# A change to a kernel

A Trainium2 kernel in Tile. Each change is traced through the code before it is run; then its result is given, and at the end why.

## The inputs

From the reference program:

~~~python
D_MODEL = 1024
BATCH = 1
SEQ = 512
DEPTH = 2
POOL_GROUPS = 4
POOL_GROUP_DIM = D_MODEL // 16
POOL_WIDTH = POOL_GROUPS * POOL_GROUP_DIM
POOL_WINDOWS = (2, 4, 8, 16)
MLA_HEADS = 8
MLA_NOPE_DIM = D_MODEL // 16
MLA_ROPE_DIM = D_MODEL // 32
MLA_V_DIM = D_MODEL // 16
MLA_Q_RANK = 3 * D_MODEL // 8
MLA_KV_RANK = D_MODEL // 4
MLA_QK_DIM = MLA_NOPE_DIM + MLA_ROPE_DIM
MLA_WIDTH = MLA_HEADS * MLA_V_DIM
ROPE_THETA = 10000.0
Q_BLOCK = 128
LRU_WIDTH = D_MODEL // 4
LRU_HEADS = 4
LRU_HEAD_DIM = LRU_WIDTH // LRU_HEADS
CONV_WIDTH = 4
LRU_C = 8.0
N_BRANCH = 3
D_FF = 4 * D_MODEL
EPS = 1e-6
IN_POOL_END = POOL_WIDTH
IN_Q_END = IN_POOL_END + MLA_Q_RANK
IN_KV_END = IN_Q_END + MLA_KV_RANK + MLA_ROPE_DIM
IN_LRU_END = IN_KV_END + LRU_WIDTH
IN_COLS = IN_LRU_END + N_BRANCH * D_MODEL
kernel_name = "hybrid_pool_mla_rglru_gated"
~~~

The reference program's inputs, by name, type and shape:

~~~text
x: float32 [1, 512, 1024]
g_mix: float32 [2, 1024]
w_in: float32 [2, 1024, 4256]
w_pool_grp: float32 [2, 4, 64, 64]
pool_scale: float32 [2, 256]
w_pool_proj: float32 [2, 256, 1024]
g_q: float32 [2, 384]
w_q_up: float32 [2, 384, 768]
g_kv: float32 [2, 256]
w_kv_up: float32 [2, 256, 1024]
w_mla_o: float32 [2, 512, 1024]
conv_w: float32 [2, 4, 256]
conv_b: float32 [2, 256]
w_lru_a: float32 [2, 4, 64, 64]
b_lru_a: float32 [2, 256]
w_lru_x: float32 [2, 4, 64, 64]
b_lru_x: float32 [2, 256]
lru_lambda: float32 [2, 256]
w_lru_proj: float32 [2, 256, 1024]
b_gate: float32 [2, 3072]
w_out: float32 [2, 1024, 1024]
g_ffn: float32 [2, 1024]
w_ff1: float32 [2, 1024, 4096]
w_ff2: float32 [2, 4096, 1024]
g_final: float32 [1024]
~~~

## The kernel

This version passes the check below.

~~~python
from contextlib import ExitStack
import numpy as np
import concourse.bass as bass
import concourse.tile as tile
from concourse import mybir
from concourse._compat import with_exitstack
F32 = mybir.dt.float32
F32R = mybir.dt.float32r
AF = mybir.ActivationFunctionType
ALU = mybir.AluOpType
PSUM = bass.MemoryType.PSUM
P = 128
D = 1024
S = 512
L = 2
KB = D // P
NH = 8
NOPE = 64
ROPE = 32
DV = 64
QR = 384
KVR = 256
LRU = 256
POOL = 256
FF = 4096
EPS = 1e-6
ROPE_THETA = 10000.0
QK_SCALE = float((NOPE + ROPE) ** -0.5)
NEG = -1.0e30
HALVES = 2
FB = FF // P // HALVES
C_CKV, C_KR, C_QL, C_LRU, C_POOL = 0, 2, 3, 6, 8
C_K, C_V, C_SMALL, C_Q, C_MIX = 10, 11, 12, 13, 17
C_OUT = C_MIX + 4 * KB
C_FF = C_OUT + KB
FF_STEP = FB + 2 * KB
NCH = C_FF + HALVES * FF_STEP
V_GMIX, V_GQ, V_GKV, V_PSC, V_CW, V_CB = 0, 8, 11, 13, 15, 23
V_BA, V_BX, V_BG, V_LAM, V_GFF = 25, 27, 29, 53, 55
NV = 63
NVEC = L * NV + KB
K_CSE, K_CSO, K_MASK, K_ID, K_ONE, K_ROT, K_CNT, K_INV = 0, 512, 1024, 1536, 1664, 1792, 1920, 1952
NCONST = 1954
@with_exitstack
def trunk(ctx: ExitStack, tc, x_in, wts, vecs, consts, out):
    nc = tc.nc
    pool = lambda name, bufs=1, **kw: ctx.enter_context(tc.tile_pool(name=name, bufs=bufs, **kw))
    const = pool("const")
    xpool = pool("xpool")
    xsp = pool("xsp")
    wpool = pool("wpool")
    tmpp = pool("tmpp")
    ps = pool("ps", space=PSUM)
    def f(ap):
        return ap.bitcast(F32)
    cst = const.tile([P, NCONST], F32, name="cst")
    vec = const.tile([P, NVEC], F32, name="vec")
    x = xpool.tile([P, KB, S], F32, name="x")
    cse, cso = cst[:, K_CSE:K_CSE + S], cst[:, K_CSO:K_CSO + S]
    mask = cst[:, K_MASK:K_MASK + S]
    ident = cst[:, K_ID:K_ID + P]
    ones = const.tile([P, P], F32R, name="ones")
    rot = const.tile([P, P], F32R, name="rot")
    epst = const.tile([P, 1], F32, name="epst")
    hb = const.tile([P, L, 28], F32, name="hb")
    sp4 = const.tile([P, L, 2], F32, name="sp4")
    nsp4 = const.tile([P, L, 2], F32, name="nsp4")
    def vcol(l, c, n=1):
        return vec[:, l * NV + c:l * NV + c + n]
    def acc(name, tag="acc", bufs=3):
        return ps.tile([P, S], F32, tag=tag, bufs=bufs, name=name)
    def tmp(name, dt=F32):
        return tmpp.tile([P, S], dt, tag="tmp", bufs=6, name=name)
    def matmuls(dst, terms):
        n = len(terms)
        for i, (a, b) in enumerate(terms):
            nc.tensor.matmul(dst, lhsT=a, rhs=b, start=(i == 0), stop=(i == n - 1))
    def three(ah, al, bh, bl):
        return [(ah, bh), (ah, bl), (al, bh)]
    loaded = {}
    def load(l, c, cols=1024, off=0):
        raw = wpool.tile([P, 1024], F32, tag="raw", bufs=3, name=f"raw{l}_{c}")
        nc.sync.dma_start(raw[:, :cols], wts[l, c, :, off:off + cols])
        return raw
    def chunk(l, c, cols=1024, off=0):
        raw = loaded.pop((l, c), None)
        if raw is None:
            raw = load(l, c, cols, off)
        hi = wpool.tile([P, 1024], F32R, tag="whi", bufs=2, name=f"whi{l}_{c}")
        lo = wpool.tile([P, 1024], F32R, tag="wlo", bufs=2, name=f"wlo{l}_{c}")
        nc.scalar.copy(hi[:, :cols], raw[:, :cols])
        nc.vector.tensor_tensor(lo[:, :cols], raw[:, :cols], f(hi[:, :cols]), op=ALU.subtract)
        return hi, lo
    def blk(t, k):
        return t[:, k * P:(k + 1) * P]
    def dense(dst, w, acts, off=0):
        terms = []
        for k, (h, lo_) in enumerate(acts):
            terms += three(blk(w[0], off + k), blk(w[1], off + k), h, lo_)
        matmuls(dst, terms)
    def split(src, hi, lo, scale=None):
        if scale is None:
            nc.scalar.copy(hi, src)
            nc.vector.tensor_tensor(lo, src, f(hi), op=ALU.subtract)
        else:
            nc.scalar.activation(hi, src, AF.Copy, scale=scale)
            nc.vector.scalar_tensor_tensor(lo, src, scale, f(hi), op0=ALU.mult, op1=ALU.subtract)
    def sumsq(blocks, name):
        s = tmpp.tile([P, S], F32, tag="ssq", bufs=2, name=f"ssq{name}")
        for i, b in enumerate(blocks):
            if i == 0:
                nc.scalar.activation(s, b, AF.Square)
            else:
                q = tmp(f"sq{name}{i}")
                nc.scalar.activation(q, b, AF.Square)
                nc.gpsimd.tensor_tensor(s, s, q, op=ALU.add)
        return s
    def rsqrt_mean(s, n, dst, name):
        h, lo = tmp(f"nh{name}", F32R), tmp(f"nl{name}", F32R)
        split(s, h, lo)
        tot = acc(f"tot{name}", "o", 1)
        matmuls(tot, [(ones, h), (ones, lo)])
        y, t = tmp(f"ny{name}"), tmp(f"nt{name}")
        nc.scalar.activation(y, tot, AF.Abs_reciprocal_sqrt, bias=epst, scale=1.0 / n)
        nc.scalar.activation(t, y, AF.Square)
        nc.vector.scalar_tensor_tensor(t, tot, n * EPS, t, op0=ALU.add, op1=ALU.mult)
        nc.vector.tensor_scalar(t, t, -0.5 / n, 1.5, op0=ALU.mult, op1=ALU.add)
        nc.vector.tensor_tensor(dst, y, t, op=ALU.mult)
    def sumsq_x(name):
        return sumsq([x[:, k, :] for k in range(KB)], name)
    def norm_x(name, r, s):
        rsqrt_mean(s, D, r, name)
    def rstd_tile(name):
        return tmpp.tile([P, S], F32, tag="rstd", bufs=2, name=f"rstd{name}")
    def gained(l, col, name):
        res = []
        for k in range(KB):
            h = xsp.tile([P, S], F32R, tag="xh", bufs=KB, name=f"xh{name}{k}")
            lo = xsp.tile([P, S], F32R, tag="xl", bufs=KB, name=f"xl{name}{k}")
            split(x[:, k, :], h, lo, vcol(l, col + k))
            res.append((h, lo))
        return res
    def setup():
        nc.scalar.dma_start(vec, vecs)
        nc.sync.dma_start(x[:, 0, :], x_in[0])
        loaded[0, 0] = load(0, 0)
        for k in range(1, KB):
            nc.sync.dma_start(x[:, k, :], x_in[k])
        loaded[0, 1] = load(0, 1)
        nc.sync.dma_start(cst, consts)
        nc.vector.memset(epst, EPS)
        nc.vector.memset(f(ones), 1.0)
    def setup_late():
        nc.vector.tensor_copy(rot, cst[:, K_ROT:K_ROT + P])
    def setup_vectors():
        for l in range(L):
            nc.vector.tensor_scalar(hb[:, l, :], vcol(l, V_BA, 28), 0.5, None, op0=ALU.mult)
        lam = const.tile([P, L, 2], F32, name="lam")
        for l in range(L):
            nc.vector.tensor_copy(lam[:, l, :], vcol(l, V_LAM, 2))
        z = const.tile([P, L, 2], F32, name="z")
        r = const.tile([P, L, 2], F32, name="r")
        s2 = const.tile([P, L, 2], F32, name="s2")
        pl = const.tile([P, L, 2], F32, name="pl")
        nc.scalar.activation(z, lam, AF.Abs)
        nc.scalar.activation(z, z, AF.Exp, scale=-1.0)
        nc.vector.tensor_scalar(r, z, 2.0, None, op0=ALU.add)
        nc.vector.reciprocal(r, r)
        nc.vector.tensor_tensor(z, z, r, op=ALU.mult)
        nc.vector.tensor_tensor(s2, z, z, op=ALU.mult)
        nc.vector.tensor_scalar(pl, s2, 1.0 / 15.0, 1.0 / 13.0, op0=ALU.mult, op1=ALU.add)
        for d in (11.0, 9.0, 7.0, 5.0, 3.0, 1.0):
            nc.vector.tensor_tensor(pl, pl, s2, op=ALU.mult)
            nc.vector.tensor_scalar(pl, pl, 1.0 / d, None, op0=ALU.add)
        nc.vector.tensor_tensor(pl, pl, z, op=ALU.mult)
        nc.vector.tensor_scalar(lam, lam, -1.0, 0.0, op0=ALU.mult, op1=ALU.max)
        nc.vector.tensor_scalar(pl, pl, 8.0, None, op0=ALU.mult)
        nc.vector.scalar_tensor_tensor(sp4, lam, 4.0, pl, op0=ALU.mult, op1=ALU.add)
        nc.vector.tensor_scalar(nsp4, sp4, -1.0, None, op0=ALU.mult)
    def mixer(l, mix, rstd, ssq, xs):
        ot = [tuple(mix.tile([P, S], F32R, tag="ot", bufs=8, name=f"ot{l}_{p}{c}") for c in "hl") for p in range(4)]
        ly = [tuple(mix.tile([P, S], F32R, tag="ly", bufs=4, name=f"ly{l}_{b}{c}") for c in "hl") for b in range(2)]
        py = [tuple(mix.tile([P, S], F32R, tag="py", bufs=4, name=f"py{l}_{b}{c}") for c in "hl") for b in range(2)]
        with ExitStack() as st:
            at = st.enter_context(tc.tile_pool(name=f"at{l}", bufs=1))
            def project(c):
                a = acc(f"in{l}_{c}")
                dense(a, chunk(l, c), xs)
                return a
            def scaled(a, dst):
                nc.vector.tensor_tensor(dst, a, rstd, op=ALU.mult)
            def latent_in(a, tag, b):
                z = at.tile([P, S], F32, tag="z", bufs=7, name=f"z{tag}{l}_{b}")
                scaled(a, z)
                return z
            def latent_norm(zs, gcol, width, tag):
                n = len(zs)
                r = tmp(f"r{tag}{l}")
                rsqrt_mean(sumsq(zs, f"{tag}{l}"), width, r, f"{tag}{l}")
                res = []
                for b in range(n):
                    h = at.tile([P, S], F32R, tag=tag, bufs=2 * n, name=f"{tag}h{l}_{b}")
                    lo = at.tile([P, S], F32R, tag=tag, bufs=2 * n, name=f"{tag}l{l}_{b}")
                    nc.vector.tensor_tensor(zs[b], zs[b], r, op=ALU.mult)
                    split(zs[b], h, lo, vcol(l, gcol + b))
                    res.append((h, lo))
                return res
            a0, a1 = project(C_CKV), project(C_CKV + 1)
            norm_x(f"m{l}", rstd, ssq)
            if l == 0:
                setup_late()
                setup_vectors()
            zc = [latent_in(a0, "ckv", 0), latent_in(a1, "ckv", 1)]
            kra = project(C_KR)
            kr = tmp(f"kr{l}")
            scaled(kra, kr)
            zq = [latent_in(project(C_QL), "ql", 0)]
            ckv = latent_norm(zc, V_GKV, KVR, "ckv")
            nc.vector.tensor_tensor(kr, kr, cso, op=ALU.mult)
            krh, krl = tmp(f"krh{l}", F32R), tmp(f"krl{l}", F32R)
            split(kr, krh, krl)
            zq.append(latent_in(project(C_QL + 1), "ql", 1))
            kt = [tuple(at.tile([P, S], F32R, name=f"kt{l}_{e}{c}") for c in "hl") for e in range(2)]
            nope = [slice(0, 64), slice(64, 128)]
            rope = [slice(64, 128), slice(0, 64)]
            kra = acc(f"kra{l}", "o", 1)
            matmuls(kra, [(rot, krh), (rot, krl)])
            for e in range(2):
                r = rope[e]
                split(kra[r], kt[e][0][r], kt[e][1][r])
            zq.append(latent_in(project(C_QL + 2), "ql", 2))
            def lru_tile(name, dt=F32):
                return at.tile([P, S], dt, tag="v", bufs=8, name=name)
            def lru_in(b):
                z = at.tile([P, S + 8], F32, tag="e", bufs=5, name=f"lz{l}_{b}")
                nc.vector.memset(z[:, 0:8], 0.0)
                scaled(project(C_LRU + b), z[:, 8:])
                u = at.tile([P, S], F32, tag="z", bufs=7, name=f"lu{l}_{b}")
                cw = lambda j: vcol(l, V_CW + 2 * j + b)
                nc.vector.tensor_scalar(u, z[:, 8:8 + S], cw(3), vcol(l, V_CB + b), op0=ALU.mult, op1=ALU.add)
                for j in (2, 1, 0):
                    o = 8 - (3 - j)
                    nc.vector.scalar_tensor_tensor(u, z[:, o:o + S], cw(j), u, op0=ALU.mult, op1=ALU.add)
                return u
            def lru(b, u):
                uh, ul = tmp(f"uh{l}_{b}", F32R), tmp(f"ul{l}_{b}", F32R)
                split(u, uh, ul)
                ra, rx = acc(f"ra{l}_{b}", "s", 2), acc(f"rx{l}_{b}", "s", 2)
                dense(ra, small, [(uh, ul)], b)
                dense(rx, small, [(uh, ul)], 2 + b)
                tr, ti = lru_tile(f"tr{l}_{b}"), lru_tile(f"ti{l}_{b}")
                nc.scalar.activation(tr, ra, AF.Tanh, bias=hb[:, l, b:b + 1], scale=0.5)
                nc.scalar.activation(ti, rx, AF.Tanh, bias=hb[:, l, 2 + b:3 + b], scale=0.5)
                av, th = lru_tile(f"av{l}_{b}"), lru_tile(f"th{l}_{b}")
                sc, ns = sp4[:, l, b:b + 1], nsp4[:, l, b:b + 1]
                nc.scalar.activation(av, tr, AF.Exp, bias=ns, scale=ns)
                nc.scalar.activation(th, tr, AF.Tanh, bias=sc, scale=sc)
                nc.vector.tensor_scalar(tr, th, 1.0, None, op0=ALU.add)
                nc.vector.reciprocal(tr, tr)
                nc.vector.tensor_tensor(th, th, tr, op=ALU.mult)
                nc.scalar.activation(th, th, AF.Sqrt, scale=0.5)
                nc.vector.scalar_tensor_tensor(ti, ti, 1.0, u, op0=ALU.add, op1=ALU.mult)
                nc.vector.tensor_tensor(th, th, ti, op=ALU.mult)
                nc.vector.tensor_tensor_scan(u, av, th, 0.0, op0=ALU.mult, op1=ALU.add)
                split(u, *ly[b])
            def pool_in(b):
                z = at.tile([P, S + 8], F32, tag="e", bufs=5, name=f"pz{l}_{b}")
                nc.gpsimd.memset(z[:, 0:8], 0.0)
                scaled(project(C_POOL + b), z[:, 8:])
                wins = (1, 2) if b == 0 else (1, 2, 4, 8)
                cur = z
                for n, w in enumerate(wins):
                    part = slice(64, 128) if n == len(wins) - 1 else slice(0, 128)
                    nxt = at.tile([P, S + 8], F32, tag="e", bufs=5, name=f"win{l}_{b}{n}")
                    if n < len(wins) - 1:
                        nc.gpsimd.memset(nxt[:, 0:8], 0.0)
                    else:
                        nc.gpsimd.tensor_copy(nxt[0:64, 8:], cur[0:64, 8:])
                    nc.gpsimd.tensor_tensor(nxt[part, 8:], cur[part, 8:], cur[part, 8 - w:8 - w + S], op=ALU.add)
                    cur = nxt
                cnt = cst[:, K_CNT + 16 * b:K_CNT + 16 * b + 16]
                nc.gpsimd.tensor_tensor(cur[:, 8:24], cur[:, 8:24], cnt, op=ALU.mult)
                m = tmp(f"pm{l}_{b}")
                nc.vector.scalar_tensor_tensor(m, cur[:, 8:], cst[:, K_INV + b:K_INV + b + 1], z[:, 8:],
                                               op0=ALU.mult, op1=ALU.subtract)
                split(m, *py[b])
            def pool_out(b):
                w = chunk(l, C_SMALL, 128, 512 + b * P)
                a = acc(f"pa{l}_{b}", "o", 1)
                dense(a, w, [py[b]])
                split(a, *py[b], vcol(l, V_PSC + b))
            small = tuple(lru_tile(f"small{l}{c}", F32R) for c in "hl")
            split(load(l, C_SMALL, 512)[:, :512], *small)
            u0 = lru_in(0)
            qlat = latent_norm(zq, V_GQ, QR, "ql")
            u1 = lru_in(1)
            pool_in(0)
            lru(0, u0)
            pool_in(1)
            lru(1, u1)
            wv = chunk(l, C_V)
            v = []
            for t in range(4):
                a = acc(f"va{l}_{t}")
                terms = []
                for k in range(2):
                    h, lo = ckv[k]
                    terms += three(blk(h, t), blk(lo, t), wv[0][:, k * S:(k + 1) * S], wv[1][:, k * S:(k + 1) * S])
                matmuls(a, terms)
                vv = tuple(at.tile([P, S], F32R, tag="v", bufs=8, name=f"v{l}_{t}{c}") for c in "hl")
                split(a, *vv)
                v.append(vv)
            wk = chunk(l, C_K)
            pt = [at.tile([P, 13, P], F32R, name=f"pt{l}{c}") for c in "hl"]
            for c in range(2):
                nc.vector.memset(f(pt[c][:, 11, :]), 0.0)
            for h in range(NH):
                if h in (1, 2):
                    pool_out(h - 1)
                e, pr = h % 2, h // 2
                if e == 0:
                    wq = chunk(l, C_Q + pr, 768)
                    a = acc(f"ka{l}_{pr}")
                    dense(a, wk, ckv, 2 * pr)
                    for o in range(2):
                        r = nope[o]
                        split(a[r], kt[o][0][r], kt[o][1][r])
                a = acc(f"qa{l}_{h}")
                dense(a, wq, qlat, 3 * e)
                q = tmp(f"q{l}_{h}")
                nc.vector.tensor_tensor(q, a, cso if e else cse, op=ALU.mult)
                qh, ql = (at.tile([P, S], F32R, tag="z", bufs=7, name=f"qt{l}_{h}{c}") for c in "hl")
                split(q, qh, ql)
                kh, kl = kt[e]
                stat = at.tile([P, 8], F32, tag="stat", bufs=3, name=f"stat{l}_{h}")
                probs = []
                for i in range(4):
                    n, nn = (i + 1) * P, max((i + 1) * P, 256)
                    sc = ps.tile([P, S], F32, tag="s", bufs=2, name=f"s{l}_{h}{i}")
                    matmuls(sc[:, :nn], three(blk(qh, i), blk(ql, i), kh[:, :nn], kl[:, :nn]))
                    p = at.tile([P, S + 8], F32, tag="e", bufs=5, name=f"p{l}_{h}{i}")
                    nc.vector.tensor_tensor_reduce(
                        out=p[:, :n], in0=sc[:, :n], in1=mask[:, S - n:], op0=ALU.add, op1=ALU.min,
                        scale=-QK_SCALE, scalar=3.0e38, accum_out=stat[:, i:i + 1])
                    nc.scalar.activation(p[:, :n], p[:, :n], AF.Exp, bias=stat[:, i:i + 1], scale=-1.0,
                                         accum_out=stat[:, 4 + i:5 + i])
                    nc.vector.reciprocal(stat[:, 4 + i:5 + i], stat[:, 4 + i:5 + i])
                    nc.vector.tensor_scalar(p[:, :n], p[:, :n], stat[:, 4 + i:5 + i], None, op0=ALU.mult)
                    probs.append(p)
                for i in range(4):
                    n = i + 1
                    tp = ps.tile([P, 4, P], F32, tag="t", bufs=2, name=f"t{l}_{h}{i}")
                    for j in range(n):
                        nc.tensor.transpose(tp[:, j, :], blk(probs[i], j), ident)
                    dst = [pt[c][:, i:i + 3 * i + 1:3, :] for c in range(2)]
                    split(tp[:, :n, :], *dst)
                o = ps.tile([P, S], F32, tag="o", bufs=1, name=f"o{l}_{h}")
                cols = slice(pr * P, (pr + 1) * P)
                for j in range(4):
                    q0 = min(j, 2)
                    rh, rl = (pt[c][:, 3 * j + q0:3 * j + 4, :] for c in range(2))
                    for m, (aa, bb) in enumerate(three(v[j][0][:, cols], v[j][1][:, cols], rh, rl)):
                        nc.tensor.matmul(o[:, q0 * P:], lhsT=aa, rhs=bb, start=(j == 0 and m == 0), stop=(j == 3 and m == 2))
                r = nope[e]
                split(o[r], ot[pr][0][r], ot[pr][1][r])
        return py, ot, ly
    def merge(l, mg, rstd, xs, branches):
        res = []
        for j in range(KB):
            gates = []
            for b in range(3):
                a = acc(f"ga{l}_{j}{b}")
                dense(a, chunk(l, C_MIX + 4 * j + b), xs)
                g = tmp(f"g{l}_{j}{b}")
                nc.vector.tensor_tensor(g, a, rstd, op=ALU.mult)
                nc.scalar.activation(g, g, AF.Tanh, bias=hb[:, l, 4 + 8 * b + j:5 + 8 * b + j], scale=0.5)
                gates.append(g)
            w = chunk(l, C_MIX + 4 * j + 3)
            off = 0
            for b, br in enumerate(branches):
                a = acc(f"pj{l}_{j}{b}")
                dense(a, w, br, off)
                off += len(br)
                nc.vector.scalar_tensor_tensor(gates[b], gates[b], 1.0, a, op0=ALU.add, op1=ALU.mult)
            nc.gpsimd.tensor_tensor(gates[0], gates[0], gates[1], op=ALU.add)
            nc.gpsimd.tensor_tensor(gates[0], gates[0], gates[2], op=ALU.add)
            h = mg.tile([P, S], F32R, tag="mgh", bufs=KB, name=f"mgh{l}_{j}")
            lo = mg.tile([P, S], F32R, tag="mgl", bufs=KB, name=f"mgl{l}_{j}")
            split(gates[0], h, lo, 0.5)
            res.append((h, lo))
        return res
    def add_x(j, a):
        nc.vector.tensor_tensor(x[:, j, :], x[:, j, :], a, op=ALU.add)
    setup()
    for l in range(L):
        xs = gained(l, V_GMIX, f"m{l}")
        rstd, ssq = rstd_tile(f"m{l}"), sumsq_x(f"m{l}")
        with ExitStack() as st:
            mix = st.enter_context(tc.tile_pool(name=f"mix{l}", bufs=1))
            branches = mixer(l, mix, rstd, ssq, xs)
            with ExitStack() as st2:
                mg = st2.enter_context(tc.tile_pool(name=f"mg{l}", bufs=1))
                merged = merge(l, mg, rstd, xs, branches)
                for j in range(KB):
                    a = acc(f"wo{l}_{j}")
                    dense(a, chunk(l, C_OUT + j), merged)
                    add_x(j, a)
        xs = gained(l, V_GFF, f"f{l}")
        rstd, ssq = rstd_tile(f"f{l}"), sumsq_x(f"f{l}")
        with ExitStack() as st:
            ffp = st.enter_context(tc.tile_pool(name=f"ff{l}", bufs=1))
            for hf in range(HALVES):
                base = C_FF + hf * FF_STEP
                act = []
                first = acc(f"f1{l}_{hf}0")
                dense(first, chunk(l, base), xs)
                if hf == 0:
                    norm_x(f"f{l}", rstd, ssq)
                for m in range(FB):
                    a = first
                    if m:
                        a = acc(f"f1{l}_{hf}{m}")
                        dense(a, chunk(l, base + m), xs)
                    t = tmp(f"ft{l}_{hf}{m}")
                    nc.vector.scalar_tensor_tensor(t, a, 0.0, rstd, op0=ALU.max, op1=ALU.mult)
                    h = ffp.tile([P, S], F32R, tag="ah", bufs=FB + 2, name=f"ah{l}_{hf}{m}")
                    lo = ffp.tile([P, S], F32R, tag="al", bufs=FB + 2, name=f"al{l}_{hf}{m}")
                    nc.scalar.activation(h, t, AF.Square)
                    nc.gpsimd.tensor_tensor(t, t, t, op=ALU.mult)
                    nc.vector.tensor_tensor(lo, t, f(h), op=ALU.subtract)
                    act.append((h, lo))
                for j in range(KB):
                    a = acc(f"f2{l}_{hf}{j}")
                    w0 = chunk(l, base + FB + 2 * j)
                    w1 = chunk(l, base + FB + 2 * j + 1)
                    terms = []
                    for k in range(FB):
                        w, kk = (w0, k) if k < 8 else (w1, k - 8)
                        terms += three(blk(w[0], kk), blk(w[1], kk), *act[k])
                    matmuls(a, terms)
                    add_x(j, a)
    rstd = rstd_tile("fin")
    norm_x("fin", rstd, sumsq_x("fin"))
    for k in range(KB):
        y = tmp(f"y{k}")
        nc.vector.scalar_tensor_tensor(y, x[:, k, :], vec[:, L * NV + k:L * NV + k + 1], rstd, op0=ALU.mult, op1=ALU.mult)
        nc.sync.dma_start(out[k], y)
def _blocks(w):
    k, m = w.shape
    return w.reshape(k // P, P, m // P, P).transpose(2, 1, 0, 3).reshape(m // P, P, k)
def _pack_weights(a):
    f = np.float32
    wts = np.zeros((L, NCH, P, 1024), f)
    o_q = POOL
    o_kv = o_q + QR
    o_kr = o_kv + KVR
    o_lru = o_kr + ROPE
    o_g = o_lru + LRU
    half = ROPE // 2
    for l in range(L):
        w = a["w_in"][l]
        kr = w[:, o_kr:o_lru]
        ks = np.concatenate([kr[:, half:], kr[:, :half]], 1)
        wi = np.concatenate([w[:, o_kv:o_kr], kr, ks, kr, ks, w[:, o_q:o_kv], w[:, o_lru:o_g], w[:, :o_q]], 1)
        wts[l, :10] = _blocks(wi)
        kv = a["w_kv_up"][l].reshape(KVR, NH, NOPE + DV)
        wts[l, C_K] = _blocks(kv[:, :, :NOPE].reshape(KVR, NH * NOPE)).transpose(1, 0, 2).reshape(P, 1024)
        wts[l, C_V] = kv[:, :, NOPE:].reshape(2, P, NH * DV).transpose(1, 0, 2).reshape(P, 1024)
        sm = wts[l, C_SMALL]
        for n, name in enumerate(("w_lru_a", "w_lru_x", "w_pool_grp")):
            for g in range(4):
                c = (2 * n + g // 2) * P + (g % 2) * 64
                sm[(g % 2) * 64:(g % 2) * 64 + 64, c:c + 64] = a[name][l, g]
        wq = a["w_q_up"][l].reshape(QR, NH, NOPE + ROPE)
        for h in range(NH):
            n_, r_ = wq[:, h, :NOPE], wq[:, h, NOPE:]
            s_ = np.concatenate([r_[:, half:], r_[:, :half]], 1)
            b = _blocks(np.concatenate([r_, s_, n_] if h % 2 else [n_, r_, s_], 1))
            wts[l, C_Q + h // 2, :, (h % 2) * QR:(h % 2 + 1) * QR] = b[0]
        gb = _blocks(w[:, o_g:])
        pp, mo, lp = (_blocks(a[n][l]) for n in ("w_pool_proj", "w_mla_o", "w_lru_proj"))
        for j in range(KB):
            for b in range(3):
                wts[l, C_MIX + 4 * j + b] = gb[8 * b + j]
            wts[l, C_MIX + 4 * j + 3] = np.concatenate([pp[j], mo[j], lp[j]], 1)
        wts[l, C_OUT:C_OUT + KB] = _blocks(a["w_out"][l])
        f1 = _blocks(a["w_ff1"][l])
        f2 = _blocks(a["w_ff2"][l])
        for hf in range(HALVES):
            base = C_FF + hf * FF_STEP
            wts[l, base:base + FB] = f1[hf * FB:(hf + 1) * FB]
            part = f2[:, :, hf * FB * P:(hf + 1) * FB * P]
            for j in range(KB):
                wts[l, base + FB + 2 * j] = part[j, :, :1024]
                wts[l, base + FB + 2 * j + 1] = part[j, :, 1024:]
    return wts
def _pack_vectors(a):
    vec = np.zeros((P, NVEC), np.float32)
    def put(c, v):
        n = v.size // P
        vec[:, c:c + n] = v.reshape(n, P).T
    for l in range(L):
        o = l * NV
        for c, name in ((V_GMIX, "g_mix"), (V_GQ, "g_q"), (V_GKV, "g_kv"), (V_PSC, "pool_scale"), (V_CW, "conv_w"),
                        (V_CB, "conv_b"), (V_BA, "b_lru_a"), (V_BX, "b_lru_x"), (V_BG, "b_gate"),
                        (V_LAM, "lru_lambda"), (V_GFF, "g_ffn")):
            put(o + c, a[name][l])
    put(L * NV, a["g_final"])
    return vec
def _constants():
    f = np.float32
    c = np.zeros((P, NCONST), f)
    inv = np.power(f(ROPE_THETA), -np.arange(0, ROPE, 2, dtype=f) / f(ROPE)).astype(f)
    ang = (np.arange(S, dtype=f)[:, None] * inv[None, :]).astype(f).astype(np.float64)
    cos, sin = np.cos(ang).T, np.sin(ang).T
    cs = np.concatenate([cos, cos, -sin, sin], 0)
    c[:, K_CSE:K_CSE + S] = np.concatenate([np.ones((64, S)), cs], 0)
    c[:, K_CSO:K_CSO + S] = np.concatenate([cs, np.ones((64, S))], 0)
    q, k = np.arange(P)[:, None], np.arange(P)[None, :]
    c[:, K_MASK + S - P:K_MASK + S] = np.where(k <= q, 0.0, NEG)
    c[:, K_ID:K_ID + P] = np.eye(P)
    c[:, K_ONE:K_ONE + P] = 1.0
    c[:, K_ROT:K_ROT + P] = (q < 64) & (q % 32 == k % 32)
    win = np.repeat(np.array([[2, 4], [8, 16]]), 64, axis=1)
    for b in range(2):
        w = win[b][:, None]
        t = np.arange(16)[None, :]
        c[:, K_CNT + 16 * b:K_CNT + 16 * b + 16] = w / np.minimum(t + 1, w)
        c[:, K_INV + b] = 1.0 / win[b]
    return c
def kernel(**inputs):
    import concourse.bacc as bacc
    from concourse.bass_utils import run_bass_kernel_spmd
    a = {k: np.asarray(v) for k, v in inputs.items()}
    arrays = {
        "x_in": np.ascontiguousarray(a["x"][0].T).reshape(KB, P, S),
        "wts": _pack_weights(a),
        "vecs": _pack_vectors(a),
        "consts": _constants(),
    }
    nc = bacc.Bacc("TRN2", target_bir_lowering=False, num_devices=1, dynamic_dma_scratch_size=1024)
    args = [nc.dram_tensor(n, v.shape, F32, kind="ExternalInput").ap() for n, v in arrays.items()]
    args.append(nc.dram_tensor("out", (KB, P, S), F32, kind="ExternalOutput").ap())
    with tile.TileContext(nc) as tc:
        trunk(tc, *args)
    r = run_bass_kernel_spmd(nc, [arrays], core_ids=[0])
    o = r.results[0]["out"]
    return np.ascontiguousarray(o.reshape(D, S).T)[None]
~~~

## The check

Each version is built for the chip and then run in the instruction-level simulator with its race detector on. The run must end, and the outputs must be finite and agree with the reference within bounds. A version can fail by a data race, a semaphore race, a deadlock, NaN or inf, wrong values, a read of memory that it has not written, or a refusal by the build. The simulator fills memory that was never written with NaN and refuses most reads of bytes that still belong to an earlier tile. Tile gives a tile its slot at its first write; tiles of one tag take their slots in the order in which the code first writes them, while other ready work may be reordered; a deadlock over slots is found when the kernel is built.

## Change 1, to the kernel above

~~~diff
--- before.py
+++ after.py
@@ -229,8 +229,6 @@
                 r = rope[e]
                 split(kra[r], kt[e][0][r], kt[e][1][r])
             zq.append(latent_in(project(C_QL + 2), "ql", 2))
-            def lru_tile(name, dt=F32):
-                return at.tile([P, S], dt, tag="v", bufs=8, name=name)
             def lru_in(b):
                 z = at.tile([P, S + 8], F32, tag="e", bufs=5, name=f"lz{l}_{b}")
                 nc.vector.memset(z[:, 0:8], 0.0)
@@ -241,17 +239,16 @@
                 for j in (2, 1, 0):
                     o = 8 - (3 - j)
                     nc.vector.scalar_tensor_tensor(u, z[:, o:o + S], cw(j), u, op0=ALU.mult, op1=ALU.add)
+                split(u, *ly[b])
                 return u
             def lru(b, u):
-                uh, ul = tmp(f"uh{l}_{b}", F32R), tmp(f"ul{l}_{b}", F32R)
-                split(u, uh, ul)
-                ra, rx = acc(f"ra{l}_{b}", "s", 2), acc(f"rx{l}_{b}", "s", 2)
-                dense(ra, small, [(uh, ul)], b)
-                dense(rx, small, [(uh, ul)], 2 + b)
-                tr, ti = lru_tile(f"tr{l}_{b}"), lru_tile(f"ti{l}_{b}")
-                nc.scalar.activation(tr, ra, AF.Tanh, bias=hb[:, l, b:b + 1], scale=0.5)
-                nc.scalar.activation(ti, rx, AF.Tanh, bias=hb[:, l, 2 + b:3 + b], scale=0.5)
-                av, th = lru_tile(f"av{l}_{b}"), lru_tile(f"th{l}_{b}")
+                w = chunk(l, C_SMALL, 256, 256 * b)
+                tr, ti = tmp(f"tr{l}_{b}"), tmp(f"ti{l}_{b}")
+                for g, t in enumerate((tr, ti)):
+                    a = acc(f"ra{l}_{b}{g}")
+                    dense(a, w, [ly[b]], g)
+                    nc.scalar.activation(t, a, AF.Tanh, bias=hb[:, l, 2 * g + b:2 * g + b + 1], scale=0.5)
+                av, th = tmp(f"av{l}_{b}"), tmp(f"th{l}_{b}")
                 sc, ns = sp4[:, l, b:b + 1], nsp4[:, l, b:b + 1]
                 nc.scalar.activation(av, tr, AF.Exp, bias=ns, scale=ns)
                 nc.scalar.activation(th, tr, AF.Tanh, bias=sc, scale=sc)
@@ -289,15 +286,11 @@
                 a = acc(f"pa{l}_{b}", "o", 1)
                 dense(a, w, [py[b]])
                 split(a, *py[b], vcol(l, V_PSC + b))
-            small = tuple(lru_tile(f"small{l}{c}", F32R) for c in "hl")
-            split(load(l, C_SMALL, 512)[:, :512], *small)
             u0 = lru_in(0)
             qlat = latent_norm(zq, V_GQ, QR, "ql")
             u1 = lru_in(1)
             pool_in(0)
-            lru(0, u0)
             pool_in(1)
-            lru(1, u1)
             wv = chunk(l, C_V)
             v = []
             for t in range(4):
@@ -317,6 +310,8 @@
             for h in range(NH):
                 if h in (1, 2):
                     pool_out(h - 1)
+                if h in (3, 5):
+                    lru((h - 3) // 2, (u0, u1)[(h - 3) // 2])
                 e, pr = h % 2, h // 2
                 if e == 0:
                     wq = chunk(l, C_Q + pr, 768)
@@ -469,8 +464,9 @@
         sm = wts[l, C_SMALL]
         for n, name in enumerate(("w_lru_a", "w_lru_x", "w_pool_grp")):
             for g in range(4):
-                c = (2 * n + g // 2) * P + (g % 2) * 64
-                sm[(g % 2) * 64:(g % 2) * 64 + 64, c:c + 64] = a[name][l, g]
+                i = g // 2 + 4 if n == 2 else 2 * (g // 2) + n
+                r = (g % 2) * 64
+                sm[r:r + 64, i * P + r:i * P + r + 64] = a[name][l, g]
         wq = a["w_q_up"][l].reshape(QR, NH, NOPE + ROPE)
         for h in range(NH):
             n_, r_ = wq[:, h, :NOPE], wq[:, h, NOPE:]
~~~

### Trace

1. Hunks in order.
 - `lru_tile` (pool `at`, tag "v") is removed.
 - `lru_in` gains `split(u, *ly[b])`, which writes the two `ly` tiles of branch b.
 - `lru` loses `uh`, `ul` and `small`. It now calls `chunk(l, C_SMALL, 256, 256 * b)` (tags "raw", "whi", "wlo"), takes `tr, ti, av, th` from tag "tmp", and takes two PSUM tiles from tag "acc" in place of tag "s".
 - The `small` load and both early `lru` calls are removed.
 - Inside the head loop, `if h in (3, 5)` calls `lru(0, u0)` and `lru(1, u1)`.
 - The packing of C_SMALL gets a new column order.

2. Packing. For n=0 (a) and g=0..3, `i = 2 * (g // 2) + n` gives 0, 0, 2, 2; for n=1 (x) it gives 1, 1, 3, 3; for n=2 it gives 4, 4, 5, 5. The reader for b=0 takes columns 0 to 255, blocks 0 and 1, which are a and x of the first two heads. For b=1 it takes 256 to 511, blocks 2 and 3. `dense(a, w, [ly[b]], g)` reads block g of that chunk, so g=0 is a and g=1 is x. `pool_out` reads 512 + 128b, blocks 4 and 5, as before. The row and column offset r keeps the diagonal form. The layouts agree.

3. Bias. `hb` starts at V_BA, so V_BA is 0 and 1 and V_BX is 2 and 3. `2 * g + b` gives 0 and 2 for b=0, then 1 and 3 for b=1. This equals the old `b` and `2 + b`.

4. Is `ly` written before the gate matmuls read it, and rewritten safely? `lru_in` writes it from u. `lru` reads it in both `dense` calls, and at the end `split(u, *ly[b])` overwrites it with the scan result. Tile tracks that write after read through the accesses. `merge` reads it later, and receives the last value. The width of every access is S. Values hold.

5. Do the operands suit their engines? Tanh reads a PSUM `acc` tile on ScalarE and writes SBUF, and the matmul operands are F32R SBUF tiles. The memset of 0 in `z` and the scan on VectorE are unchanged. `hi[:, :256]` is written and only blocks 0 and 1 are read, so no unwritten column is touched.

6. Tag "z" has 7 slots. First writes are zc0, zc1, zq0, zq1, zq2, u0, u1, then two `qt` tiles per head. u0 now lives until head 3 and u1 until head 5. The latent tiles are finished after their norms, so five slots serve the `qt` pairs when slots come from a free pool. Even if ql of head 2 had to follow u0's own slot, the question would be whether `lru(0)` can run before it, which depends on the resources of `lru`. These are counted next.

7. Tag "tmp" has 6 slots. `lru(0)` needs tr, ti, av and th, with q of head 2 before them and q of head 3 behind. Four plus one is five, so this tag alone blocks nothing. Tag "raw" has 3 slots, and each is free once its hi and lo have been made.

8. Tags "whi" and "wlo" have 2 slots each. Who holds them at head 3? `wk = chunk(l, C_K)` is made before the loop and is read by `dense(a, wk, ckv, 2 * pr)` at h = 0, 2, 4 and 6, so it is held until head 6. `wq = chunk(l, C_Q + pr, 768)` of pr=1 is made at h=2 and read by `dense(a, wq, qlat, 3 * e)` at h=2 and again at h=3. The call to `lru` stands ahead of that second read. Both slots are therefore live when `lru(0)` asks for a third pair.

9. Does the existing `pool_out(0)` at h=1 meet the same situation? There wk and wq of pr=0 are live, and the chunk of `pool_out(0)` must wait for `qa` of head 1, which comes later in the code. That matmul takes its PSUM tile from tag "acc", while `pool_out` uses `acc(f"pa{l}_{b}", "o", 1)`. No tag forces `qa` of head 1 behind `pa`: the PE work of `qa` is ready and can be moved ahead. It frees wq, the chunk gets its slot, `pa` runs, and o of head 1 follows in tag "o". This closes for the old call, because its PSUM tag differs from that of `qa`.

10. Is the new call free in the same way? It writes `a = acc(f"ra{l}_{b}{g}")`, with default tag "acc". The order of first writes in "acc" around head 3 is ka of pair 1, qa of head 2, ra00, ra01, qa of head 3. Tiles of one tag are first written in code order, so the first matmul into qa of head 3 may not precede the first matmul into ra00. The three slots of "acc" do not help, since the order, and not the space, is the bar.

11. The chain follows.
 - ra00 reads `w[0]`, hence needs the scalar copy into the new whi tile.
 - That copy needs a "whi" slot, held by wk or by wq of pair 1.
 - wq of pair 1 is released only after the matmuls of qa of head 3, which must follow ra00 in tag "acc".
 - wk is released only after ka of pair 3 at h=6. That ka is also in tag "acc" behind ra00.
 Both exits lead back to ra00. "wlo" closes the same ring.

12. Can any reordering break it? Sending head 3's `qa` first violates the tag order of "acc". Sending the wq of pair 2 first would need a "whi" slot itself and stands later in its tag. The cycle lies in l=0 and holds on every schedule.

13. Head 5 repeats the shape: wk lives until head 6, wq of pair 2 is read at h=5 after `lru(1, u1)`, and ra10 precedes qa of head 5 in "acc". An even head would have differed, since the older wq is finished before the new one is made.

14. Remaining places. The removed users of tag "v" leave only the eight `vv` tiles in 8 slots. Tag "s" now serves scores alone. `sc` inside `lru` is local. The tags kept have the same sizes, so space does not grow.

15. Weighing. Values, packing, biases and operand rules hold. One fault stands: at head 3 `lru` wants a third weight chunk while wk and wq hold both slots, and its PSUM tile in "acc" stands ahead of the only matmul that would release wq. The forecast is a slot deadlock found while the kernel is built, before any simulated value exists.

Verdict before the run: it deadlocks (chance of passing: 4 in 100).

### Result

The version deadlocked.

~~~text
DeadlockException: Deadlock detected!
Tile whi0_12_1070 (needed by I-1072, InstTensorCopy from kernel.py::91) is waiting for a slot of tag 'whi' of pool 'wpool' (bufs=2); all of that tag's slots are held by whi0_10_732, whi0_14_963.
Tile raw0_16_1417 (needed by I-1418, InstDMACopy from kernel.py::83) is waiting for a slot of tag 'raw' of pool 'wpool' (bufs=3); all of that tag's slots are held by raw0_12_1068, raw0_12_1296, raw0_15_1189.
If the tiles on a line above must be live at the same time, raise bufs= for their tag or give some of them another tag.
  line 540, in kernel: with tile.TileContext(nc) as tc:
~~~

## Trying a fix

Steps 8 to 11 found this fault: whi0_12_1070 is the hi tile of `lru(0)`, whi0_10_732 is wk and whi0_14_963 is wq of pair 1. The raw line, up to raw0_16_1417, is the queue behind it; step 13 covers head 5.

~~~diff
--- before.py
+++ after.py
@@ -311,6 +311,6 @@
                 if h in (1, 2):
                     pool_out(h - 1)
-                if h in (3, 5):
-                    lru((h - 3) // 2, (u0, u1)[(h - 3) // 2])
+                if h in (2, 4):
+                    lru(h // 2 - 1, (u0, u1)[h // 2 - 1])
                 e, pr = h % 2, h // 2
                 if e == 0:
~~~

At heads 2 and 4 the last reader of the old wq, qa of head 1 or 3, precedes ra in "acc". Its slot can pass to the chunk of `lru`, then to the new wq, while wk keeps the other. At head 2 the chunk of `pool_out(1)` goes first and ends with pa in "o", which needs only head 1 to finish. Tag "tmp" needs four tiles plus a q or two, within six. A later hidden deadlock is the remaining, small risk. Chance of passing: 90 in 100.

The patched version passed the check.

The run confirms that the build finds an order and that the values agree with heads 2 and 4; it was not run on a chip. The two calls were moved together, so neither is proven alone. The patch cures the fault and adds no wait by hand. It gives up one head of the delay before each `lru`. `pool_out(0)` at head 1 keeps the odd-head shape, but tag "o" keeps it out of the ring and it needs no mending.

## Why change 1 failed

The deciding rule is the stated one that tiles of one tag are first written in code order. It put qa of head 3, the only release of the `wq` of pair 1, behind `ra` in "acc", while `ra` needed the chunk that waited for that `wq`. Before the change, `lru` took no weight chunk: `small` lay in tag "v", `ra` and `rx` in tag "s", and both calls stood ahead of `wk` and of every `wq`.

On a chip. The build stops while the instructions are being ordered, so no program exists and nothing reaches a chip.

The trace in hindsight. Steps 8, 10 and 11 decided it, and they hold: two `whi` slots in use, and the "acc" order closing the ring. Step 7 counts five, yet it names four gate tiles and the `q` of heads 2 and 3, which are six if all are live at once; with 6 slots `tmp` still fits. The same step says that a `raw` slot is free once hi and lo are made, but did not follow the case where they cannot be made, which is the message's second line. Step 9 is borne out by the passing run, in which `pool_out(0)` still stands at head 1. Step 13's cycle at head 5 was not run in isolation; its closing remark, that an even head would have differed, is what the patched version uses.

To carry over. When a call that needs a slot stands between two uses of a tile, and that tile and others still in use hold all the slots of the tag, check whether anything the call writes after it gets the slot shares a tag with a first write that the later use needs. First writes within a tag keep code order, so free slots in that tag do not help.
